# A change to a kernel

A Trainium2 kernel in raw Bass. Each change is traced through the code before it is run; then its result is given, and at the end why.

## The inputs

From the reference program:

~~~python
D_MODEL = 1024
BATCH = 1
SEQ = 512
DEPTH = 2
DEC_BATCH = 1
DEC_SEQ = 512
PAST_LEN = 128
GRID_W = 64
EPS = 1e-6
MLA_HEADS = 8
QK_NOPE = 64
QK_ROPE = 32
V_DIM = 64
Q_LORA = 256
KV_LORA = 256
ROPE_THETA = 10000.0
ATTN_BLOCK = 128
MLA_WIDTH = MLA_HEADS * V_DIM
NA_HEADS = 8
NA_DIM = 64
NA_WIN_H = 8
NA_WIN_W = 16
NA_WIDTH = NA_HEADS * NA_DIM
MIX0_WIDTH = MLA_WIDTH + NA_WIDTH
IN0_SIZES = (Q_LORA, KV_LORA, QK_ROPE, NA_WIDTH, NA_WIDTH, NA_WIDTH, MIX0_WIDTH)
IN0_WIDTH = sum(IN0_SIZES)
ML_HEADS = 4
ML_INNER = 2 * D_MODEL
ML_DIM = ML_INNER // ML_HEADS
ML_CONV = 5
QKV_BLOCK = 4
QKV_NB = ML_INNER // QKV_BLOCK
ML_CHUNK = 128
N_EVEN = (DEPTH + 1) // 2
N_ODD = DEPTH // 2
kernel_name = 'hybrid_mla_natten_mlstm_encoder'
~~~

The reference program's inputs, by name, type and shape:

~~~text
x_prompt: float32 [1, 512, 1024]
x_sample: float32 [1, 512, 1024]
c_prompt: float32 [1, 1024]
c_sample: float32 [1, 1024]
g_norm: float32 [2, 1024]
w_ada: float32 [2, 1024, 3072]
b_ada: float32 [2, 3072]
g_final: float32 [1024]
w_in0: float32 [1, 1024, 3104]
g_qlat: float32 [1, 256]
g_kvlat: float32 [1, 256]
w_uq: float32 [1, 256, 768]
w_ukv: float32 [1, 256, 1024]
na_rpb: float32 [1, 8, 15, 31]
w_out0: float32 [1, 1024, 1024]
w_in1: float32 [1, 1024, 4096]
conv_w: float32 [1, 5, 2048]
conv_b: float32 [1, 2048]
w_q: float32 [1, 512, 4, 4]
w_k: float32 [1, 512, 4, 4]
w_v: float32 [1, 512, 4, 4]
w_gate: float32 [1, 6144, 16]
b_gate: float32 [1, 16]
g_mh: float32 [1, 2048]
skip: float32 [1, 2048]
w_out1: float32 [1, 2048, 1024]
~~~

## The kernel

This version passes the check below. Parts that the changes do not touch are left out, as marked.

~~~python
from collections import namedtuple
import concourse.bass as bass
from concourse import mybir
F32 = mybir.dt.float32
F32R = mybir.dt.float32r
ALU = mybir.AluOpType
ACT = mybir.ActivationFunctionType
AX = mybir.AxisListType
P = 128
D = 1024
T = 512
G = 2
DC = D // P
TM = T // P
EPS = 1e-6
LAT = 256
HEADS = 8
NOPE, ROPE, VD = 64, 32, 64
QK = NOPE + ROPE
NA_D = 64
GRID_W = 64
ROWS = T // GRID_W
WIN_W = 16
# ... lines 24 to 26 left out
HC = IC // ML_H
ML_D = INNER // ML_H
# ... lines 29 to 42 stand in the diff
CONST_EARLY = CONST["perm"][0]
FOLD_QKV, FOLD_GATE, FOLD_BIF, FOLD_W = 0, 3 * 64, 3 * 64 + 3 * 16 * 16, 3 * 64 + 3 * 16 * 16 + 2
B_LAT, B_NAQK, B_NAV, B_KR = 0, 4, 12, 16
# ... lines 46 to 48 left out
SLOTS = 3
# ... lines 50 to 62 stand in the diff
                           " dve_h act_h n_square n_gpsimd n_tensor n_rstd fin_tensor fin_rstd fin_scale fin_out")
# ... lines 64 to 66 left out
def trunk(nc, xs, rows_in, fold_in, w_ada, blocks_in, up_q, up_kv, rpb_pad, const_in, out):
    a_rows = nc.dram_tensor("a_rows", (2 * ML_H, T), F32, kind="Internal").ap()
# ... lines 69 to 75 stand in the diff
            sems[name] = nc.alloc_semaphore(name)
        return sems[name]
# ... lines 78 to 80 left out
    def take(n, at=None):
        lo = free[0] if at is None else at
        if at is None:
            free[0] += (n + 7) // 8 * 8
        assert lo + n <= 53200, (lo, n)
        return nc.alloc_sbuf_tensor_at(f"at_{lo}_{n}", [P, n], F32, offset=arena_at + 4 * lo)[:, :]
    def chunks(ap, w):
        return ap.rearrange("p (c w) -> p c w", w=w)
    def take_r(name, n, at=None):
        lo = free[0] if at is None else at
# ... lines 91 to 95 left out
    def cst(name, rows=P):
        a, b = CONST[name]
        return const[0:rows, a:b]
    ident = cst("ident")
# ... lines 100 to 121 left out
    LAYER = free[0]
# ... lines 123 to 135 left out
    W0 = LAYER
    N0 = W0 + 12 * T
# ... lines 138 to 147 left out
    assert free[0] <= N0
    uq_r = (chunks(take_r("uq_hi", 2 * 768, at=xT_lo), 768), chunks(take_r("uq_lo", 2 * 768, at=at_uq), 768))
    ukv_r = (chunks(take_r("ukv_hi", 2 * 1024, at=xT_lo + 2 * 768), 1024), chunks(take_r("ukv_lo", 2 * 1024, at=at_ukv), 1024))
    lat_r = (chunks(take_r("lat_hi", 4 * T, at=V0 + 4 * T), T), chunks(take_r("lat_lo", 4 * T, at=at_lat), T))
# ... lines 152 to 160 stand in the diff
    sq = chunks(take(2 * T, at=W0 + 4 * T), T)
    naq = pair("naq", N0, N0 + 4 * T, n=4)
    nak = pair("nak", N0 + 8 * T, N0 + 12 * T, n=4)
    def by_token(at):
# ... lines 165 to 171 stand in the diff
    t1 = chunks(take(3 * T, at=N0 + 16 * T), T)
    qpe = chunks(take(2 * T, at=htmp_lo), T)
    navT = chunks(take(2 * T, at=htmp_lo), T)
    lsq = chunks(take(4 * T, at=N0 + 20 * T), T)
    ada_q = [take(2 * T, at=V0 + n * T) for n in (2, 9)]
    ada_rows = take(T, at=acc_lo)
    nsq = chunks(take(2 * T, at=N0 + 22 * T), T)
# ... lines 179 to 184 left out
    nmx = take(64)
    rsum = take(64)
    rinv = take(64)
# ... lines 188 to 221 left out
    def ps(n):
        return PS[n // 2][:, n % 2 * T:n % 2 * T + T]
# ... lines 224 to 233 left out
    TURN_BANK = (5, 6, 6)
# ... lines 235 to 237 left out
    def ada_part(p, k, q, n):
        col = 2 * DC * p + 4 * q
# ... lines 240 to 263 left out
    def ada_add(dve, p):
        dve.wait_ge(sem("ada_T"), p + 1)
        lo = VA["bada"][0] + 2 * DC * p
        o = mod.rearrange("p l c g -> p (l c) g")[:, 2 * DC * p:2 * DC * (p + 1)].rearrange("p (q n) g -> p q n g", q=4)
        src = ps(TURN_BANK[p]).rearrange("p (n q r) -> p q n r", n=4, q=4)[:, :, :, 0:G]
        bias = vecA[:, lo:lo + 2 * DC].rearrange("p (q n) -> p q n", q=4).unsqueeze(3).to_broadcast([P, 4, 4, G])
# ... lines 270 to 354 left out
    def p_vector(dve):
# ... lines 356 to 361 left out
        def expand(c):
            for w in range(3):
                a = Araw[:, w, c, :].unsqueeze(1).to_broadcast([P, 32, 4])
                dve.tensor_tensor(X[:, w, c, :].rearrange("p (n i) -> p n i", i=4), a, blk, ALU.mult).then_inc(sem("p_X"), 1)
# ... lines 366 to 382 left out
        ada_add(dve, 0)
# ... lines 384 to 389 stand in the diff
        def wait_split(pe, b):
            pe.wait_ge(sem("w_lo"), at("w_lo", b + 1))
        def act_split(act, b):
# ... lines 393 to 399 left out
            act.activation(whi[:, n % PAIRS, :, cols], wring[:, n % SLOTS, :, cols], ACT.Copy).then_inc(sem("w_hi"), 1)
        def dve_split(dve, b):
# ... lines 402 to 405 left out
            if b == B_KR:
                dve.tensor_tensor(whi[:, n % PAIRS, :, ROPE:2 * ROPE], wring[:, n % SLOTS, :, 0:ROPE],
                                  whi[:, n % PAIRS, :, 0:ROPE].bitcast(F32), ALU.subtract).then_inc(sem("w_lo"), 1)
# ... lines 409 to 426 left out
                pool.wait_ge(sem("sq_done"), at("sq_done", DC * (n - 1) + c + 1))
                if c == 0:
                    pool.tensor_copy(acc, sqb[:, 0]).then_inc(sem("sq_added"), 1)
                else:
                    pool.wait_ge(sem("sq_added"), at("sq_added", (DC - 1) * (n - 1) + c))
                    pool.tensor_tensor(acc, acc, sqb[:, c % 2], ALU.add).then_inc(sem("sq_added"), 1)
        def pe_mean_square(pe, n, bank, sqb):
            pe.wait_ge(sem("sq_added"), at("sq_added", (DC - 1) * n))
            pe.matmul(ps(bank), cst("ones"), acc, start=True, stop=False)
            pe.wait_ge(sem("sq_done"), at("sq_done", DC * n))
            pe.matmul(ps(bank), cst("ones"), sqb[:, (DC - 1) % 2], start=False, stop=True).then_inc(sem("ms_full"), 1)
        def dve_h(dve, n, l, h, src, splits={}, which=range(DC + 1)):
# ... lines 439 to 451 left out
        def act_h(act, n, l, h, which=range(DC)):
# ... lines 453 to 503 left out
            pe.wait_ge(sem("sq_added"), at("sq_added", (DC - 1) * 2))
            pe.matmul(ps(bank), cst("ones"), acc, start=True, stop=False)
            pe.wait_ge(sem("sq_done"), at("sq_done", DC * 2))
            pe.matmul(ps(bank), cst("ones"), sq1[:, (DC - 1) % 2], start=False, stop=True).then_inc(sem("ms_full"), 1)
        def fin_rstd(act, bank):
            act.preload_act_table(ACT.Ln)
            act.wait_ge(sem("ms_full"), at("ms_full", 2))
            act.activation(y_rstd, ps(bank), ACT.Ln, bias=cst("eps"), scale=1.0 / D).then_inc(sem("fin_ms"), 1)
            act.wait_ge(sem("fin_ms"), at("fin_ms", 1))
            act.activation(y_rstd, y_rstd, ACT.Exp, scale=-0.5).then_inc(sem("fin_rs"), 1)
        def fin_scale(dve, j):
            dve.wait_ge(sem("fin_rs"), at("fin_rs", 1))
            dve.wait_ge(sem("x_gfin"), at("x_gfin", j + 1))
            dve.tensor_tensor(xT[:, j], xT[:, j], y_rstd, ALU.mult).then_inc(sem("fin_y"), 1)
# ... lines 518 to 521 left out
        def a_sync(sp):
            def latent_weights():
                sp.dma_start(uq, up_q).then_inc(sem("up_in"), 16)
                sp.dma_start(ukv, up_kv).then_inc(sem("up_in"), 16)
# ... lines 526 to 540 stand in the diff
                        sp.wait_ge(sem("p_fold"), IC)
                    else:
                        sp.wait_ge(sem("blk_done"), B_END * g + 1)
                    latent_weights()
                if g == 0 and 5 <= b < 5 + 2 * (HEADS + 1) and b % 2:
# ... lines 546 to 555 left out
            if g == 0:
                sp.wait_ge(sem("t2_out"), at("t2_out", 16 * HEADS))
            for n in range(2):
                sp.wait_ge(sem(f"sg_out{n}"), at(f"sg_out{n}", 16 * (DC // 2)))
            stream_weights(sp, B_OUT0)
        def a_gpsimd(pool):
# ... lines 562 to 572 stand in the diff
                    pe.wait_ge(sem("rstd_done"), at("rstd_done", 1))
                pe.wait_ge(sem("a_dve" if c % 2 else "a_act"), at("a_dve" if c % 2 else "a_act", 2 + c // 2 + 1))
                if c >= 2:
                    pe.wait_ge(sem("nav_out"), at("nav_out", c - 1))
                for m in range(TM):
                    last = pe.transpose(ps(7 if c % 2 else 4)[:, m * P:(m + 1) * P],
                                        navT[:, c % 2, m * P:(m + 1) * P], ident)
                last.then_inc(sem("nav_full"), 1)
            def bank_free(b):
                if b < B_NAQK:
                    pe.wait_ge(sem("a_dve" if b % 2 else "a_act"), at("a_dve" if b % 2 else "a_act", b // 2 + 1))
                elif b < B_NAV:
                    pe.wait_ge(sem("naqk_lo"), at("naqk_lo", b - B_NAQK + 1))
                elif b < B_KR:
                    pe.wait_ge(sem("a_dve" if b % 2 else "a_act"), at("a_dve" if b % 2 else "a_act", 2 + (b - B_NAV) // 2 + 1))
# ... lines 588 to 629 left out
        def a_vector(dve):
            for b in range(B_OUT0):
                if b < B_NAQK and b % 2:
                    dve.wait_ge(sem("blk_done"), at("blk_done", b + 1))
                    dve.tensor_copy(lat[:, b], ps(b % 4)).then_inc(sem("a_dve"), 1)
                if b == B_NAV + 3:
                    for n, rs in enumerate((lrs[:, 0], lrs[:, 1])):
                        dve.wait_ge(sem("lat_rstd"), at("lat_rstd", n + 1))
                        for c in range(2):
                            dve.scalar_tensor_tensor(lat[:, 2 * n + c], lat[:, 2 * n + c],
                                                     va("gkv" if n else "gq", c), rs, ALU.mult, ALU.mult)\
# ... lines 641 to 654 stand in the diff
                dve_split(dve, b + PAIRS)
                if B_GATE + 1 <= b < B_GATE + 5:
                    for e in range(2):
                        n = b - B_GATE - 1 + 4 * e
                        dve.wait_ge(sem("up_hi"), at("up_hi", 2 * (b - B_GATE - 1) + e + 1))
                        dve.tensor_tensor(up_pieces[n][2], up_pieces[n][0], up_pieces[n][1].bitcast(F32), ALU.subtract)\
                            .then_inc(sem("up_lo"), 1)
# ... lines 662 to 672 left out
        def a_scalar(act):
# ... lines 674 to 677 left out
            for b in range(B_OUT0):
                if b == 3 and g:
                    groups[g - 1].fin_rstd(act, FIN_BANK)
                if b == B_NAQK + 2:
                    for c in range(4):
                        act.wait_ge(sem("a_dve" if c % 2 else "a_act"), at("a_dve" if c % 2 else "a_act", c // 2 + 1))
                        act.activation(lsq[:, c], lat[:, c], ACT.Square).then_inc(sem("lat_sq"), 1)
                if b == B_NAV:
# ... lines 686 to 689 left out
                    for n in range(2):
                        act.wait_ge(sem("lat_ln"), at("lat_ln", n + 1))
                        act.activation(lrs[:, n], lnl[:, n], ACT.Exp, scale=-0.5).then_inc(sem("lat_rstd"), 1)
                if b < B_NAQK and b % 2 == 0:
                    act.wait_ge(sem("blk_done"), at("blk_done", b + 1))
                    act.activation(lat[:, b], ps(b % 4), ACT.Copy).then_inc(sem("a_act"), 1)
                if B_NAQK <= b < B_NAV:
# ... lines 697 to 708 stand in the diff
                if b >= B_GATE:
# ... lines 710 to 728 left out
                        act.activation(up_pieces[n][1], up_pieces[n][0], ACT.Copy).then_inc(sem("up_hi"), 1)
        QS = QK ** -0.5
        J_KR, J_QPE, J_QN, J_QR, J_KN, J_END = 0, 1, 3, 7, 9, 13
        def b_bank(n):
            return ps((n + 4) % 8 if n < 8 else n - 8)
        def b_scalar(act):
# ... lines 735 to 743 left out
            for h in range(4, HEADS):
                lo = 32 * (h % 4)
# ... lines 746 to 753 left out
        def b_vector(dve):
            if g == 0:
                dve.wait_ge(sem("const_in"), 16)
                dve.wait_ge(sem("t2_out"), 16 * HEADS)
# ... lines 758 to 760 left out
            dve.tensor_tensor(t0[0:ROPE, 2], b_bank(J_KR)[ROPE:2 * ROPE], cst("cos")[ROPE:2 * ROPE], ALU.mult).then_inc(sem("b_kt"), 1)
            dve.tensor_tensor(t1[0:ROPE, 2], b_bank(J_KR)[0:ROPE], cst("sin", ROPE), ALU.mult).then_inc(sem("b_t1"), 1)
# ... lines 763 to 765 left out
            for k in range(2):
                dve.wait_ge(sem("b_full"), at("b_full", J_QR + k + 1))
                dve.tensor_tensor(t1[:, k], b_bank(J_QR + k), cst("sin"), ALU.mult).then_inc(sem("b_t1"), 1)
# ... lines 769 to 772 left out
                else:
                    for h in range(4):
                        lo = 32 * h
# ... lines 776 to 786 left out
                pool.tensor_tensor(t0[:, k], qpe[:, k], cst("cos"), ALU.mult).then_inc(sem("b_t0"), 1)
# ... lines 788 to 791 left out
        def b_tensor(pe):
            pe.wait_ge(sem("up_lo"), at("up_lo", 8))
            if g == 0:
                pe.wait_ge(sem("const_in"), 16)
            for n in range(J_END):
# ... lines 797 to 809 left out
                elif J_QR <= n < J_KN:
                    pe.wait_ge(sem("b_act"), at("b_act", n - J_QR + 1))
                    last = pe.matmul(o, cst("perm"), qpe[:, n - J_QR], start=True, stop=True)
                else:
                    w, lo, c = (uq_r, 512 + (n - J_QPE) * P, 0) if n < J_QN else (uq_r, (n - J_QN) * P, 0) if n < J_QR \
                        else (ukv_r, (n - J_KN) * P, 2)
                    for k in range(2):
# ... lines 817 to 836 stand in the diff
                sp.dma_start(sg0[:, c % 2], sg_kept[c]).then_inc(sem(f"sg_in{c % 2}"), 16)
            sp.wait_ge(sem("b_rs"), at("b_rs", 1))
            for c in range(2):
# ... lines 840 to 854 stand in the diff
                    pe.wait_ge(sem("b_v"), at("b_v", m - 1))
                tok = slice(m * P, (m + 1) * P)
# ... lines 857 to 860 left out
            def score_pair(j):
                u, half = attention_pair(j)
                if j == 0:
                    pe.wait_ge(sem("b_qr"), at("b_qr", 4))
                    pe.wait_ge(sem("b_kpes"), at("b_kpes", HEADS - 1))
                    pe.wait_ge(sem("b_act"), at("b_act", 2 + HEADS))
# ... lines 867 to 874 left out
                if j >= 2:
                    pe.wait_ge(sem("c_exp"), at("c_exp", j - 1))
# ... lines 877 to 880 left out
                last.then_inc(sem("c_s"), 1)
            def score_quad(j):
                u, half = attention_pair(j)
                n = (u - HEADS) // 2
                if j == MLA_END:
# ... lines 886 to 900 stand in the diff
                    if j == 0:
                        pe.wait_ge(sem("b_kn_act"), at("b_kn_act", 4))
                    if j >= 1:
                        pe.wait_ge(sem("c_pd" if q else "c_pa"), at("c_pd" if q else "c_pa", j))
# ... lines 905 to 911 stand in the diff
                n = u // 2
                if j == 1:
# ... lines 914 to 928 stand in the diff
                if i < MLA_END:
                    score_pair(i)
                    if i < TM:
                        latent_values(i)
                elif i < HALVES and i % 2 == 0:
# ... lines 934 to 947 left out
        def c_vector(dve):
            def lo_o(c):
# ... lines 950 to 962 stand in the diff
                    if u < HEADS:
                        dve.tensor_reduce(nmx[:, 2 * i:2 * i + 2], ps2(i % 2).rearrange("p (e t) -> p e t", e=2), AX.X,
# ... lines 965 to 984 stand in the diff
                    if j >= 4:
                        dve.wait_ge(sem("c_pv"), at("c_pv", j - 3))
# ... lines 987 to 994 stand in the diff
                    act.wait_ge(sem("b_vf"), at("b_vf", i + 1))
                    act.activation(vmla[:, i], ps(V_BANK[i]).rearrange("p (h d) -> p h d", d=VD), ACT.Copy).then_inc(sem("b_v"), 1)
                if LT <= i < HALVES + LT:
                    j = i - LT
                    act.wait_ge(sem("c_t"), at("c_t", 2 * j + 1))
                    if j >= 4:
                        act.wait_ge(sem("c_pv"), at("c_pv", j - 3))
                    act.activation(PT[j % 4][:, 0:T], ps(4), ACT.Copy).then_inc(sem("c_pa"), 1)
                if i < HALVES:
                    u = attention_pair(i)[0]
                    act.wait_ge(sem("c_max"), at("c_max", i + 1))
                    if i == 3:
# ... lines 1007 to 1029 stand in the diff
            b = B_OUT0 + j
            if k == 0:
                wait_split(pe, b)
                if j == 0:
                    pe.wait_ge(sem("c_max"), at("c_max", HALVES))
                if j >= 4:
                    pe.wait_ge(sem("x_upd"), at("x_upd", j - 3))
            if j < 2:
                pe.wait_ge(sem("d_o"), at("d_o", k + 1))
# ... lines 1039 to 1082 left out
                    act.wait_ge(sem("sq_added"), at("sq_added", j - 1))
                act.activation(sq[:, j % 2], xT[:, j], ACT.Square).then_inc(sem("sq_done"), 1)
# ... lines 1085 to 1089 left out
        E_BANK, GATE_BANK = 4, 7
# ... lines 1091 to 1095 left out
                    pe.wait_ge(sem("e_conv"), at("e_conv", TAPS * (c - 2)))
# ... lines 1097 to 1136 left out
            act.wait_ge(sem("e_conv"), at("e_conv", TAPS * (c + 1)))
            act.activation(xc[:, c], yconv[:, c % 2], ACT.Silu, bias=va("convb", c)).then_inc(sem("e_xc"), 1)
        def dve_up(dve):
# ... lines 1140 to 1147 left out
            for c in range(IC):
                src, y = up_bank(c), yconv[:, c % 2]
# ... lines 1150 to 1152 left out
                    dve.wait_ge(sem("e_xc"), at("e_xc", c - 1))
                dve.tensor_scalar(y, src, vb("convw", 2 * IC + c), None, ALU.mult).then_inc(sem("e_conv"), 1)
                for n, t in enumerate((0, 1, 3, 4)):
                    d = t - 2
                    lo, hi = max(0, -d), T - max(0, d)
                    dve.wait_ge(sem("e_conv"), at("e_conv", TAPS * c + n + 1))
                    dve.scalar_tensor_tensor(y[:, lo:hi], src[:, lo + d:hi + d], vb("convw", t * IC + c),
                                             y[:, lo:hi], ALU.mult, ALU.add).then_inc(sem("e_conv"), 1)
# ... lines 1161 to 1163 left out
            pe.wait_ge(sem("e_xc"), at("e_xc", c0 + 2))
# ... lines 1165 to 1174 left out
            pe.matmul(ps(GATE_BANK)[0:40], cst("sel"), gate_part, start=True, stop=True).then_inc(sem("f_pe"), 1)
# ... lines 1176 to 1193 left out
                        sp.wait_ge(sem("u_z"), at("u_z", n - 1))
# ... lines 1195 to 1230 left out
        def e_gpsimd(pool):
            def split_x(h, c):
                n = h * HC + c
                pool.wait_ge(sem("e_xc"), at("e_xc", n + 1))
# ... lines 1235 to 1240 left out
            def masked(h):
# ... lines 1242 to 1244 left out
                for d in range(2):
                    mask = cst("dmf" if d else "dmb").unsqueeze(1).to_broadcast([P, TM, P])
# ... lines 1247 to 1262 left out
                    pool.tensor_tensor(xc[:, n], xc[:, n], sz[:, n % 2], ALU.mult).then_inc(sem("u_z"), 1)
# ... lines 1264 to 1295 left out
                    pe.wait_ge(sem("e_conv"), at("e_conv", TAPS * (IC + c - 4)))
# ... lines 1297 to 1309 left out
                    pe.wait_ge(sem("e_xc"), at("e_xc", n + 1))
# ... lines 1311 to 1384 left out
                    pe.wait_ge(sem("u_lo"), at("u_lo", c + 1))
# ... lines 1386 to 1427 left out
        def e_scalar(act):
# ... lines 1429 to 1463 left out
                    act.wait_ge(sem("u_z"), at("u_z", n + 1))
                    act.activation(u_H[0][:, n], xc[:, n], ACT.Copy).then_inc(sem("u_hi"), 1)
# ... lines 1466 to 1524 left out
            for b in range(B_TAIL + 1, B_END):
# ... lines 1526 to 1539 left out
                j, half = out1_block(b)
# ... lines 1541 to 1543 left out
                        act.wait_ge(sem("sq_added"), at("sq_added", (DC - 1) + j - 1))
                    act.activation(sq1[:, j % 2], xT[:, j], ACT.Square).then_inc(sem("sq_done"), 1)
                    act.wait_ge(sem("sq_done"), at("sq_done", DC + j + 1))
                    act.activation(xT[:, j], xT[:, j], ACT.Copy, scale=va("gfin", j)).then_inc(sem("x_gfin"), 1)
        def e_vector(dve):
# ... lines 1549 to 1580 left out
            def gate_columns():
                dve.wait_ge(sem("f_pe"), at("f_pe", 3))
                src = ps(GATE_BANK)[:, 0:64].rearrange("p (m k r) -> p m k r", m=4, k=2)
# ... lines 1584 to 1595 left out
            def weights(h, i):
# ... lines 1597 to 1600 left out
                for d in range(2):
                    lo, hi = reach(d, i)
# ... lines 1603 to 1613 left out
                lo, hi = i * P, (i + 1) * P
# ... lines 1615 to 1620 left out
            def stats(h, m):
                dve.wait_ge(sem("g_num"), at("g_num", 4 * h + m + 1))
                link(dve.bn_stats(bnst[:, 6 * m:6 * m + 6], ps(4 + m)))
                if h > 0:
                    dve.wait_ge(sem("g_rs"), at("g_rs", 4 * (h - 1) + m + 1))
                dve.bn_aggr(mv[:, m], bnst[:, 6 * m:6 * m + 6]).then_inc(sem("g_mv"), 1)
# ... lines 1627 to 1629 left out
                    dve.wait_ge(sem("u_hi"), at("u_hi", n + 1))
                    dve.tensor_tensor(u_H[1][:, n], xc[:, n], u_H[0][:, n].bitcast(F32), ALU.subtract)\
                        .then_inc(sem("u_lo"), 1)
# ... lines 1633 to 1699 left out
            for b in range(B_TAIL + 2, B_END):
# ... lines 1701 to 1706 left out
                j, half = out1_block(b)
# ... lines 1708 to 1752 left out
def constants():
    import numpy as np
    c = np.zeros((P, CONST_W), np.float32)
    def put(name, v, rows=P):
        a, b = CONST[name]
        c[0:rows, a:b] = v
    put("ident", np.eye(P))
    perm = np.zeros((P, P))
# ... lines 1761 to 1765 left out
    put("krsum", np.concatenate([np.tile(perm[0:ROPE, 0:ROPE], (2, 1)), np.tile(np.eye(ROPE), (2, 1))], axis=1), 2 * ROPE)
    put("ones", 1.0)
    inv = (np.float32(1.0) / (np.float32(10000.0) ** (np.arange(0, ROPE, 2, dtype=np.float32) / np.float32(ROPE)))).astype(np.float32)
    ang = (np.arange(T, dtype=np.float32)[:, None] * inv[None, :]).astype(np.float32)
    put("cos", np.tile(np.cos(ang).T, (8, 1)))
    put("sin", np.tile(np.sin(ang).T, (8, 1)))
# ... lines 1772 to 1780 stand in the diff
    put("eps", EPS)
    put("one", 1.0)
    put("mhalf", -0.5)
    sel = np.zeros((P, 40), np.float32)
# ... lines 1785 to 1791 left out
def vectors(a):
    import numpy as np
    rows = np.zeros((2 * P, P), np.float32)
    def put(at, v):
        v = v.reshape(-1, P)
        rows[at:at + len(v)] = v
    put(0, a["c_prompt"])
    put(8, a["c_sample"])
    for tile, name, key in ((VA, "gn", "g_norm"), (VA, "bada", "b_ada"), (VA, "gfin", "g_final"), (VA, "gq", "g_qlat"),
                            (VA, "gkv", "g_kvlat"), (VA, "convb", "conv_b"), (VB, "convw", "conv_w"), (VB, "gmh", "g_mh"),
                            (VB, "skip", "skip")):
        put((P if tile is VB else 0) + tile[name][0], a[key])
    return rows
def blocks(w_in0, w_out0, w_in1, w_out1):
# ... lines 1806 to 1809 left out
    for b in range(B_END):
# ... lines 1811 to 1826 left out
        else:
            j, half = out1_block(b)
# ... lines 1829 to 1835 left out
def folded(a):
    import numpy as np
    c = np.zeros((P, FOLD_W), np.float32)
    for w, key in enumerate(("w_q", "w_k", "w_v")):
        c[:, FOLD_QKV + 64 * w:FOLD_QKV + 64 * (w + 1)] = a[key][0].reshape(IC, P, 4).transpose(1, 0, 2).reshape(P, 64)
    c[:, FOLD_GATE:FOLD_BIF] = a["w_gate"][0].reshape(3 * IC, P, 16).transpose(1, 0, 2).reshape(P, 3 * IC * 16)
    c[0:8, FOLD_BIF:FOLD_W] = a["b_gate"][0].reshape(2, 2, 4).transpose(0, 2, 1).reshape(8, 2)
# ... lines 1843 to 1851 stand in the diff
    import concourse.bacc as bacc
    from concourse.bass_utils import run_bass_kernel_spmd
    a = {k: np.asarray(v) for k, v in inputs.items()}
    arrays = {
        "xs": np.stack([a[k][0].T.reshape(DC, P, T).transpose(1, 0, 2) for k in ("x_prompt", "x_sample")]),
# ... lines 1857 to 1869 left out
~~~

## The check

Each version is built for the chip and then run in the instruction-level simulator with its race detector on. The run must end, and the outputs must be finite and agree with the reference within bounds. A version can fail by a data race, a semaphore race, a deadlock, NaN or inf, wrong values, a read of memory that it has not written, or a refusal by the build. The simulator fills memory that was never written with NaN and refuses most reads of bytes that still belong to an earlier tile.

## Change 1, to the kernel above

~~~diff
--- before.py
+++ after.py
@@ -29,14 +29,14 @@
 TAPS = 5
 NEG = -1e30
 RPB_R, RPB_C = 15, 31
-PADW = 128
-BANDS = 14
+HALF_W = GRID_W // 8
+BLK_W = GRID_W // TM
 VA = dict(c=(0, 16), gn=(16, 32), bada=(32, 80), gfin=(80, 88), gq=(88, 90), gkv=(90, 92), convb=(92, 108))
 VB = dict(convw=(0, 80), gmh=(80, 96), skip=(96, 112))
 CONST = {}
 _at = 0
 for _n, _w in (("ident", P), ("blk", 32), ("ones", P), ("mf", 1), ("mb", 1), ("eps", 1), ("one", 1), ("mhalf", 1), ("pad", 3),
-               ("perm", P), ("cos", T), ("sin", T), ("dmf", P), ("dmb", P), ("band", GRID_W), ("sel", 40), ("krsum", 2 * ROPE)):
+               ("perm", P), ("cos", T), ("sin", T), ("dmf", P), ("dmb", P), ("band", 2 * BLK_W), ("edge", 2), ("sel", 40), ("krsum", 2 * ROPE)):
     CONST[_n] = (_at, _at + _w)
     _at += _w
 CONST_W = _at
@@ -50,13 +50,13 @@
 PAIRS = 2
 PER_GROUP = dict(
     a_act=4, a_dve=4, b_act=10, b_full=13, b_kn=4, b_kn_act=4, b_kpe=1, b_kpes=7, b_qr=4, b_qr_act=4, b_rs=1, b_kt=1, b_t0=2, b_t1=3, b_v=4, b_vf=4, blk_done=81,
-    c_exp=32, c_max=32, c_nrm=32, c_pa=32, c_pd=32, c_pv=32, c_ri=32, c_s=32, c_t=64, d_hi=8, d_o=8, d_tmp=8, e_conv=80, e_xc=16,
+    c_exp=24, c_max=24, c_nrm=24, c_pa=24, c_pd=24, c_pv=24, c_ri=24, c_s=24, c_t=48, d_hi=8, d_o=8, d_tmp=8, e_conv=80, e_xc=16,
     e_xm=16, f_colc=2, f_dve=9, f_pe=3, f_row=4, f_sc=4, fin_ms=1, fin_rs=1, fin_y=8, g_Am=8, g_D=56, g_P=32, g_Pn=16,
     g_ab=128, g_ar=16, g_dve=80, g_fac=32, g_hn=16, g_kf=16, g_kh=16, g_kk=16, g_mv=16, g_num=16, g_ph=16, g_pt=16, g_rs=16,
     g_s=16, g_skx=16, g_t=16, g_tr=16, g_u=16, g_v=16, g_vf=16, g_vh=16, g_xh=16, g_xs=16, h_hi=16, h_lo=16, h_scaled=16,
     kr_done=1, lat_ln=2, lat_ms=2, lat_ready=4, lat_rstd=2, lat_sq=4, ln_done=1, ms_full=2, naqk_hi=8, naqk_lo=8, nav_full=4, nav_out=4,
     nx_add=7, nx_ln=1, nx_ms=1, nx_sq=8, rstd_done=2, sg_done=8, sg_in0=64, sg_in1=64, sg_out0=64, sg_out1=64, shl=2,
-    sq_added=14, sq_done=16, t2_band=8, t2_in0=64, t2_in1=64, t2_out=128, t2_raw0=128, t2_raw1=128, up_hi=8, up_lo=8, u_hi=16, u_lo=16, u_z=16,
+    sq_added=14, sq_done=16, t2_band=8, t2_in0=48, t2_in1=48, t2_in2=32, t2_out=128, t2_raw0=64, t2_raw1=64, up_hi=8, up_lo=8, u_hi=16, u_lo=16, u_z=16,
     up_in=32, w_lo=81, x_back=16, x_gfin=8, x_out=16, x_upd=16, y_hi=8, y_lo=8, z_bias=1, z_in0=128, z_in1=128, z_norm=2,
     z_out0=128, z_out1=128, z_sg=16)
 Group = namedtuple("Group", "a_sync a_gpsimd a_tensor a_scalar a_vector e_sync e_gpsimd e_tensor e_scalar e_vector act_split dve_split stream_weights"
@@ -69,7 +69,7 @@
     z_kept = nc.dram_tensor("z_kept", (IC, P, T), F32, kind="Internal").ap()
     sg_kept = nc.dram_tensor("sg_kept", (DC, P, T), F32, kind="Internal").ap()
     x_kept = nc.dram_tensor("x_kept", (P, DC * T), F32, kind="Internal").ap()
-    t2_masked = nc.dram_tensor("t2_masked", (HEADS, P, BANDS * GRID_W), F32, kind="Internal").ap()
+    t2_masked = nc.dram_tensor("t2_masked", (HEADS, P, T), F32, kind="Internal").ap()
     sems = {}
     def sem(name):
         if name not in sems:
@@ -152,9 +152,8 @@
     up_pieces = [(w[:, k], w_r[0][:, k], w_r[1][:, k]) for w, w_r in ((uq, uq_r), (ukv, ukv_r)) for k in range(2)]
     up_pieces += [(lat[:, c], lat_r[0][:, c], lat_r[1][:, c]) for c in range(4)]
     Pt = take(8 * T, at=W0).rearrange("p (s u t) -> p s u t", s=4, t=T)
-    T2 = chunks(take(2 * 896, at=W0 + 8 * T), 896)
+    T2 = chunks(take(3 * T, at=W0 + 8 * T), T)
     PT = [take(2 * T, at=at) for at in (V0 + 4 * T, V0 + 6 * T, N0 + 16 * T, N0 + 18 * T)]
-    assert W0 + 8 * T + 2 * 896 <= N0
     sg_new = chunks(take(2 * T, at=V0), T)
     sg0 = chunks(take(2 * T, at=htmp_lo), T)
     otmp = [take(T, at=rstd_lo), take(T, at=acc_lo)]
@@ -165,7 +164,8 @@
         return take(4 * T, at=at).rearrange("p (m h d) -> p m h d", m=TM, h=HEADS)
     nav = by_token(N0 + 20 * T)
     vmla = by_token(V0)
-    T2raw = chunks(take(2 * 896, at=N0 + 16 * T), 896)
+    T2raw = chunks(take(T, at=N0 + 16 * T), T // 2)
+    T2new = chunks(take(2 * T, at=N0 + 17 * T), T)
     qcat = chunks(take(8 * T, at=Q0), T)
     kcat = chunks(take(8 * T, at=K0), T)
     t0 = chunks(take(3 * T, at=V0), T)
@@ -384,6 +384,32 @@
         dve.wait_ge(sem("mod_set"), 3)
         dve.wait_ge(sem("rstd_done"), 1)
         groups[0].dve_h(dve, 0, 0, h_A, xT, splits={1: 0, 2: 1})
+    def by_col(ap):
+        return ap.rearrange("p (r c) -> p r c", c=GRID_W)
+    def query_cols(ap, i):
+        if i == TM - 1:
+            return by_col(ap).rearrange("p r (u c) -> p r u c", c=HALF_W)[:, :, 0:8:7]
+        return by_col(ap)[:, :, BLK_W * i + HALF_W:BLK_W * (i + 1) + HALF_W]
+    def key_cols(ap, i):
+        v = by_col(ap).rearrange("p r (v c) -> p v r c", c=BLK_W)
+        return v[:, 0:TM:TM - 1] if i == TM - 1 else v[:, i:i + 2]
+    def by_block(ap):
+        return ap.rearrange("p (v r c) -> p r v c", v=TM, c=BLK_W)
+    def in_blocks(ap):
+        return by_col(ap).rearrange("p r (v c) -> p r v c", c=BLK_W)
+    def query_sources(ap):
+        return by_col(ap)[:, :, HALF_W:GRID_W - HALF_W].rearrange("p r (i c) -> p r i c", c=BLK_W), query_cols(ap, TM - 1)
+    def query_parts(ap):
+        return ap[:, 0:T - P].rearrange("p (i r c) -> p r i c", r=ROWS, c=BLK_W), \
+            ap[:, T - P:T].rearrange("p (r u c) -> p r u c", r=ROWS, c=HALF_W)
+    def source_pieces(ap):
+        x = by_col(ap)
+        return [x[:, :, BLK_W * i + HALF_W:BLK_W * (i + 1) + HALF_W] for i in range(TM - 1)] + [x[:, :, 0:HALF_W], x[:, :, GRID_W - HALF_W:GRID_W]]
+    def query_pieces(ap):
+        x = [ap[:, i * P:(i + 1) * P].rearrange("p (r c) -> p r c", c=BLK_W) for i in range(TM)]
+        return x[:TM - 1] + [x[TM - 1][:, :, 0:HALF_W], x[TM - 1][:, :, HALF_W:BLK_W]]
+    def stats(j):
+        return slice(2 * j, 2 * j + 2) if j < 2 * HEADS else slice(4 * j - 4 * HEADS, 4 * j - 4 * HEADS + 4)
     def group(g):
         def at(name, n):
             return PER_GROUP[name] * g + n
@@ -526,15 +552,13 @@
             def bias_tables(h):
                 if h < HEADS:
                     if h >= 2:
-                        sp.wait_ge(sem("t2_out"), at("t2_out", 16 * (h - 1)))
-                    for rr in range(2):
-                        src = bass.AP(tensor=rpb_pad.tensor, offset=h * RPB_R * PADW + (1 - rr) * PADW,
-                                      ap=[[1, GRID_W], [PADW, BANDS], [1, GRID_W]])
-                        sp.dma_start(T2raw[64 * rr:64 * rr + 64, h % 2].rearrange("p (e k) -> p e k", k=GRID_W), src)\
-                            .then_inc(sem(f"t2_raw{h % 2}"), 16)
+                        sp.wait_ge(sem("t2_band"), at("t2_band", h - 1))
+                    src = bass.AP(tensor=rpb_pad.tensor, offset=h * BLK_W * RPB_R * 2 * BLK_W,
+                                  ap=[[2 * BLK_W, ROWS], [RPB_R * 2 * BLK_W, BLK_W], [1, T // 2]])
+                    sp.dma_start(T2raw[:, h % 2], src).then_inc(sem(f"t2_raw{h % 2}"), 16)
                 if h >= 1:
                     sp.wait_ge(sem("t2_band"), at("t2_band", h))
-                    sp.dma_start(t2_masked[h - 1], T2raw[:, (h - 1) % 2]).then_inc(sem("t2_out"), 16)
+                    sp.dma_start(t2_masked[h - 1], T2new[:, (h - 1) % 2]).then_inc(sem("t2_out"), 16)
             for b in range(B_OUT0):
                 if b == 1:
                     if g == 0:
@@ -562,11 +586,20 @@
             if g:
                 return
             pool.wait_ge(sem("const_in"), 16)
-            band = cst("band").unsqueeze(1).to_broadcast([P, BANDS, GRID_W])
+            parts = [P, 2, ROWS, BLK_W]
+            band = cst("band").rearrange("p (b c) -> p b c", b=2).unsqueeze(2).to_broadcast(parts)
+            edge = cst("edge").unsqueeze(2).unsqueeze(3).to_broadcast(parts)
             for h in range(HEADS):
-                pool.wait_ge(sem(f"t2_raw{h % 2}"), at(f"t2_raw{h % 2}", 32 * (h // 2 + 1)))
-                t = T2raw[:, h % 2].rearrange("p (e k) -> p e k", k=GRID_W)
-                pool.tensor_tensor(t, t, band, ALU.add).then_inc(sem("t2_band"), 1)
+                pool.wait_ge(sem(f"t2_raw{h % 2}"), at(f"t2_raw{h % 2}", 16 * (h // 2 + 1)))
+                if h >= 2:
+                    pool.wait_ge(sem("t2_out"), at("t2_out", 16 * (h - 1)))
+                t = T2raw[:, h % 2, ::-1].rearrange("p (k w) -> p k w", w=2 * BLK_W)
+                near = t.rearrange("p k (b c) -> p b k c", b=2)
+                wrap = t[:, :, HALF_W:HALF_W + BLK_W].unsqueeze(1).to_broadcast(parts)
+                for o, v, mask in ((0, near, band), (T // 2, wrap, edge)):
+                    new = T2new[:, h % 2, o:o + T // 2].rearrange("p (b k c) -> p b k c", b=2, c=BLK_W)
+                    last = pool.tensor_tensor(new, v, mask, ALU.add)
+                last.then_inc(sem("t2_band"), 1)
         def a_tensor(pe):
             def token_major(c):
                 if c == 0:
@@ -641,14 +674,15 @@
                                 .then_inc(sem("lat_ready"), 1)
                 if B_NAV <= b < B_KR and b % 2:
                     dve.wait_ge(sem("blk_done"), at("blk_done", b + 1))
-                    dve.tensor_copy(navT[:, (b - B_NAV) % 2], ps(b % 4)).then_inc(sem("a_dve"), 1)
+                    dve.tensor_copy(by_block(navT[:, (b - B_NAV) % 2]), in_blocks(ps(b % 4))).then_inc(sem("a_dve"), 1)
                 if B_NAQK <= b < B_NAV:
                     n = b - B_NAQK
                     dve.wait_ge(sem("naqk_hi"), at("naqk_hi", n + 1))
                     o = (naq if n < 4 else nak)
                     if n < 4:
-                        dve.scalar_tensor_tensor(naq[1][:, n], ps(b % 4), NA_D ** -0.5, naq[0][:, n].bitcast(F32),
-                                                 ALU.mult, ALU.subtract).then_inc(sem("naqk_lo"), 1)
+                        for lo, hi, scores in zip(query_pieces(naq[1][:, n]), query_pieces(naq[0][:, n].bitcast(F32)), source_pieces(ps(b % 4))):
+                            last = dve.scalar_tensor_tensor(lo, scores, NA_D ** -0.5, hi, ALU.mult, ALU.subtract)
+                        last.then_inc(sem("naqk_lo"), 1)
                     else:
                         dve.tensor_tensor(nak[1][:, n - 4], ps(b % 4), nak[0][:, n - 4].bitcast(F32), ALU.subtract)\
                             .then_inc(sem("naqk_lo"), 1)
@@ -697,12 +731,14 @@
                     n = b - B_NAQK
                     act.wait_ge(sem("blk_done"), at("blk_done", b + 1))
                     if n < 4:
-                        act.activation(naq[0][:, n], ps(b % 4), ACT.Copy, scale=NA_D ** -0.5).then_inc(sem("naqk_hi"), 1)
+                        for hi, scores in zip(query_parts(naq[0][:, n]), query_sources(ps(b % 4))):
+                            last = act.activation(hi, scores, ACT.Copy, scale=NA_D ** -0.5)
+                        last.then_inc(sem("naqk_hi"), 1)
                     else:
                         act.activation(nak[0][:, n - 4], ps(b % 4), ACT.Copy).then_inc(sem("naqk_hi"), 1)
                 if B_NAV <= b < B_KR and b % 2 == 0:
                     act.wait_ge(sem("blk_done"), at("blk_done", b + 1))
-                    act.activation(navT[:, (b - B_NAV) % 2], ps(b % 4), ACT.Copy).then_inc(sem("a_act"), 1)
+                    act.activation(by_block(navT[:, (b - B_NAV) % 2]), in_blocks(ps(b % 4)), ACT.Copy).then_inc(sem("a_act"), 1)
                 if b == B_KR:
                     act.wait_ge(sem("blk_done"), at("blk_done", b + 1))
                     act.activation(kr[0:2 * ROPE], ps(b % 4)[0:2 * ROPE], ACT.Copy).then_inc(sem("kr_done"), 1)
@@ -817,20 +853,23 @@
                         last = three(pe, o, (w[0][:, k, lo:lo + P], w[1][:, k, lo:lo + P]), (lat_r[0][:, c + k], lat_r[1][:, c + k]),
                                      k == 0, k == 1)
                 last.then_inc(sem("b_full"), 1)
-        HALVES = 2 * HEADS * 2
+        HALVES = 2 * HEADS + HEADS
         def attention_pair(j):
+            if j >= MLA_END:
+                return HEADS + j - MLA_END, 0
             quad, e = divmod(j, 2)
             return 2 * (quad // 2) + e, quad % 2
         LT, LV, LO = 3, 4, 5
-        MLA_END = HALVES // 2
+        MLA_END = 2 * HEADS
+        GATED = (8, 12, 16, 20, 22, 24, 26, 28)
         def s_bank(j):
             return 2 * (j % 2)
         V_BANK = (6, 7, 6, 7)
         def c_sync(sp):
             def bias(h):
-                if h >= 2:
-                    sp.wait_ge(sem("c_max"), at("c_max", MLA_END + 4 * ((h - 2) // 2) + 2 + h % 2 + 1))
-                sp.dma_start(T2[:, h % 2], t2_masked[h]).then_inc(sem(f"t2_in{h % 2}"), 16)
+                if h >= 3:
+                    sp.wait_ge(sem("c_max"), at("c_max", MLA_END + h - 2))
+                sp.dma_start(T2[:, h % 3], t2_masked[h]).then_inc(sem(f"t2_in{h % 3}"), 16)
             def gate(c):
                 if c >= 2:
                     sp.wait_ge(sem("d_tmp"), at("d_tmp", c - 1))
@@ -840,15 +879,17 @@
                 gate(c)
             sp.wait_ge(sem("b_full"), at("b_full", J_END))
             sp.wait_ge(sem("b_v"), at("b_v", TM))
-            for h in range(2):
+            for h in range(3):
                 bias(h)
             sp.dma_start(xT, xs[g]).then_inc(sem("xT_in"), 16)
             for c in range(2, 5):
                 gate(c)
-            for h in range(2, HEADS):
+            for h in range(3, 7):
                 bias(h)
-                if h % 2:
-                    gate(5 + (h - 3) // 2)
+            gate(5)
+            bias(7)
+            gate(6)
+            gate(7)
         def c_tensor(pe):
             def latent_values(m):
                 if m >= 2:
@@ -886,15 +927,16 @@
                     pe.wait_ge(sem("c_exp"), at("c_exp", j))
                 else:
                     pe.wait_ge(sem("c_max"), at("c_max", j))
-                for m in range(2):
-                    col = (2 * half + m) * P
+                for m in range(TM):
                     for s, (a, b) in enumerate(((0, 0), (0, 1), (1, 0))):
                         for e in range(2):
                             r = 64 * e
-                            last = pe.matmul(ps(s_bank(j + e) + m), naq[a][r:r + 64, n, col:col + P], nak[b][r:r + 64, n],
-                                             start=(s == 0), stop=(s == 2))
-                            if m == 1 and s == 2:
+                            o = ps(s_bank(j + e) + m // 2)[:, 2 * P * (m % 2):2 * P * (m % 2 + 1)]
+                            last = pe.matmul(o.rearrange("p (b r c) -> p b r c", b=2, c=BLK_W), naq[a][r:r + 64, n, m * P:(m + 1) * P],
+                                             key_cols(nak[b][r:r + 64, n], m), start=(s == 0), stop=(s == 2))
+                            if m == TM - 1 and s == 2:
                                 last.then_inc(sem("c_s"), 1)
+            NEAR = ((3, 0), (0, 0)), ((1, 1), (2, 0)), ((0, 1), (1, 0)), ((2, 1), (3, 1))
             def turn(j):
                 pe.wait_ge(sem("c_nrm"), at("c_nrm", j + 1))
                 for q in range(2):
@@ -905,7 +947,8 @@
                     for s in (2 * q, 2 * q + 1):
                         for e in range(2):
                             col = 2 * P * (s % 2) + P * e
-                            last = pe.transpose(ps(4 + q)[:, col:col + P], Pt[:, j % 4, e, s * P:(s + 1) * P], ident)
+                            m, k = (e, s) if j < MLA_END else (NEAR[s][e][0] // 2, 2 * (NEAR[s][e][0] % 2) + NEAR[s][e][1])
+                            last = pe.transpose(ps(4 + q)[:, col:col + P], Pt[:, j % 4, m, k * P:(k + 1) * P], ident)
                     last.then_inc(sem("c_t"), 1)
             def values_of_two(j):
                 u, half = attention_pair(j)
@@ -914,15 +957,32 @@
                     pe.wait_ge(sem("b_v"), at("b_v", TM))
                 if half == 0 and n >= 2:
                     pe.wait_ge(sem("d_tmp"), at("d_tmp", n - 1))
-                v = vmla if u < HEADS else nav
                 pe.wait_ge(sem("c_pa"), at("c_pa", j + 1))
+                if u >= HEADS:
+                    near_values(j, n)
+                    return
                 for s in range(TM):
                     if s == 2:
                         pe.wait_ge(sem("c_pd"), at("c_pd", j + 1))
                     for e in range(2):
                         last = pe.matmul(ps(6 + n % 2)[64 * e:64 * e + 64, 2 * P * half:2 * P * half + 2 * P],
-                                         v[:, s, (2 * n + e) % HEADS], PT[(j - 1 + e) % 4][:, 2 * P * s:2 * P * s + 2 * P],
+                                         vmla[:, s, 2 * n + e], PT[(j - 1 + e) % 4][:, 2 * P * s:2 * P * s + 2 * P],
                                          start=(s == 0), stop=(s == TM - 1))
+                        if s == TM - 1:
+                            last.then_inc(sem("c_pv"), 1)
+            def near_values(j, n):
+                for s, v in enumerate((0, 2, 1, 3)):
+                    if s == 2:
+                        pe.wait_ge(sem("c_pd"), at("c_pd", j + 1))
+                    for e in range(2):
+                        o = ps(6 + n % 2)[64 * e:64 * e + 64]
+                        w = nav[:, v, (2 * n + e) % HEADS]
+                        if v % 3:
+                            parts = [(by_col(o)[:, :, BLK_W * v - HALF_W:BLK_W * v + 3 * HALF_W].rearrange("p r (i c) -> p i r c", c=BLK_W), 0, 2)]
+                        else:
+                            parts = [(query_cols(o, NEAR[s][k][0]), k, k + 1) for k in range(2)]
+                        for q, lo, hi in parts:
+                            last = pe.matmul(q, w, PT[(j - 1 + e) % 4][:, 2 * P * s + P * lo:2 * P * s + P * hi], start=(s < 2), stop=(s >= 2))
                         if s == TM - 1:
                             last.then_inc(sem("c_pv"), 1)
             for i in range(HALVES + LV):
@@ -950,13 +1010,13 @@
                 dve.wait_ge(sem("d_hi"), at("d_hi", c + 1))
                 dve.tensor_tensor(o_D[1][:, c], otmp[c % 2], o_D[0][:, c].bitcast(F32), ALU.subtract).then_inc(sem("d_o"), 1)
             for i in range(HALVES + 7):
-                if i >= 8 and i % 4 == 0:
-                    c = i // 4 - 2
-                    dve.wait_ge(sem("c_pv"), at("c_pv", 4 * c + 4))
+                if i in GATED:
+                    c = GATED.index(i)
+                    dve.wait_ge(sem("c_pv"), at("c_pv", i - LV))
                     dve.wait_ge(sem(f"sg_in{c % 2}"), at(f"sg_in{c % 2}", 16 * (c // 2 + 1)))
                     dve.tensor_tensor(otmp[c % 2], ps(6 + c % 2), sg0[:, c % 2], ALU.mult).then_inc(sem("d_tmp"), 1)
-                if i >= 10 and i % 4 == 2:
-                    lo_o(i // 4 - 2)
+                if i - 2 in GATED:
+                    lo_o(GATED.index(i - 2))
                 if i < HALVES:
                     u, half = attention_pair(i)
                     dve.wait_ge(sem("c_s"), at("c_s", i + 1))
@@ -965,20 +1025,19 @@
                                           ALU.max, negate=True).then_inc(sem("c_max"), 1)
                     else:
                         h = u - HEADS
-                        if half == 0:
-                            dve.wait_ge(sem(f"t2_in{h % 2}"), at(f"t2_in{h % 2}", 16 * (h // 2 + 1)))
+                        dve.wait_ge(sem(f"t2_in{h % 3}"), at(f"t2_in{h % 3}", 16 * (h // 3 + 1)))
                         dve.wait_ge(sem("c_t"), at("c_t", 2 * (i - 3)))
-                        for e in range(2):
-                            col = 6 - 2 * (2 * half + e)
-                            bias = T2[:, h % 2].rearrange("p (e k) -> p e k", k=GRID_W)[:, col:col + ROWS, ::-1]
-                            last = dve.tensor_tensor_reduce(chunks(Pt[:, i % 4, e], GRID_W),
-                                                            chunks(ps(s_bank(i) + e), GRID_W), bias, -1.0, 3.0e38,
-                                                            ALU.add, ALU.min, nmx[:, 2 * i + e:2 * i + e + 1])
+                        for m in range(TM):
+                            lo, wrap = 2 * P * (m % 2), 2 * P * (m // (TM - 1))
+                            n = stats(i).start + m
+                            last = dve.tensor_tensor_reduce(Pt[:, i % 4, m // 2, lo:lo + 2 * P], ps(s_bank(i) + m // 2)[:, lo:lo + 2 * P],
+                                                            T2[:, h % 3, wrap:wrap + 2 * P], -1.0, 3.0e38,
+                                                            ALU.add, ALU.min, nmx[:, n:n + 1])
                         last.then_inc(sem("c_max"), 1)
                 if 1 <= i < HALVES + 1:
                     j = i - 1
                     dve.wait_ge(sem("c_exp"), at("c_exp", j + 1))
-                    dve.reciprocal(rinv[:, 2 * j:2 * j + 2], rsum[:, 2 * j:2 * j + 2]).then_inc(sem("c_ri"), 1)
+                    dve.reciprocal(rinv[:, stats(j)], rsum[:, stats(j)]).then_inc(sem("c_ri"), 1)
                 if LT <= i < HALVES + LT:
                     j = i - LT
                     dve.wait_ge(sem("c_t"), at("c_t", 2 * j + 2))
@@ -987,8 +1046,8 @@
                     dve.tensor_copy(PT[j % 4][:, T:2 * T], ps(5)).then_inc(sem("c_pd"), 1)
         def c_scalar(act):
             for i in range(HALVES + LO + 1):
-                if i >= 9 and i % 4 == 1:
-                    c = i // 4 - 2
+                if i - 1 in GATED:
+                    c = GATED.index(i - 1)
                     act.wait_ge(sem("d_tmp"), at("d_tmp", c + 1))
                     act.activation(o_D[0][:, c], otmp[c % 2], ACT.Copy).then_inc(sem("d_hi"), 1)
                 if i < TM:
@@ -1007,23 +1066,23 @@
                         act.wait_ge(sem("b_vf"), at("b_vf", TM))
                     if i >= 4:
                         act.wait_ge(sem("c_t"), at("c_t", 2 * (i - 3)))
-                    for e in range(2):
-                        n = 2 * i + e
+                    for m, n in enumerate(range(stats(i).start, stats(i).stop)):
                         if u < HEADS:
-                            last = act.activation(Pt[:, i % 4, e], ps(s_bank(i) + e), ACT.Exp, bias=nmx[:, n:n + 1],
+                            last = act.activation(Pt[:, i % 4, m], ps(s_bank(i) + m), ACT.Exp, bias=nmx[:, n:n + 1],
                                                   accum_out=rsum[:, n:n + 1])
                         else:
-                            last = act.activation(Pt[:, i % 4, e], Pt[:, i % 4, e], ACT.Exp, bias=nmx[:, n:n + 1],
-                                                  scale=-1.0, accum_out=rsum[:, n:n + 1])
+                            near = Pt[:, i % 4, m // 2, 2 * P * (m % 2):2 * P * (m % 2 + 1)]
+                            last = act.activation(near, near, ACT.Exp, bias=nmx[:, n:n + 1], scale=-1.0, accum_out=rsum[:, n:n + 1])
                     last.then_inc(sem("c_exp"), 1)
         def c_gpsimd(pool):
             for j in range(HALVES):
                 if j == 0:
                     pool.wait_ge(sem("b_kpes"), at("b_kpes", HEADS - 1))
                 pool.wait_ge(sem("c_ri"), at("c_ri", j + 1))
-                for e in range(2):
-                    n = 2 * j + e
-                    last = pool.tensor_scalar(Pt[:, j % 4, e], Pt[:, j % 4, e], rinv[:, n:n + 1], 1.0, ALU.mult, ALU.mult)
+                w = T if j < MLA_END else T // 2
+                for m, n in enumerate(range(stats(j).start, stats(j).stop)):
+                    p = chunks(Pt[:, j % 4].rearrange("p u t -> p (u t)"), w)[:, m]
+                    last = pool.tensor_scalar(p, p, rinv[:, n:n + 1], 1.0, ALU.mult, ALU.mult)
                 last.then_inc(sem("c_nrm"), 1)
         MS_BANK, Z_BANK = 7, 0
         def out0(pe, j, k):
@@ -1772,9 +1831,9 @@
     s, t = np.arange(P)[:, None], np.arange(P)[None, :]
     put("dmf", np.where(t < s, -NEG, 0.0))
     put("dmb", np.where(t > s, -NEG, 0.0))
-    col, key = np.arange(P)[:, None] % GRID_W, np.arange(GRID_W)[None, ::-1]
-    lo = np.clip(col - WIN_W // 2, 0, GRID_W - WIN_W)
-    put("band", np.where((key >= lo) & (key < lo + WIN_W), 0.0, NEG))
+    col, key = np.arange(P)[:, None] % BLK_W, np.arange(2 * BLK_W)[None, :]
+    put("band", np.where((key >= col) & (key < col + WIN_W), 0.0, NEG))
+    put("edge", np.where(col // HALF_W == np.arange(2)[None, :], 0.0, NEG))
     put("blk", (np.arange(P)[:, None] // 4 == np.arange(32)[None, :]).astype(np.float32))
     put("mf", (np.arange(P)[:, None] < 4).astype(np.float32))
     put("mb", (np.arange(P)[:, None] >= 4).astype(np.float32))
@@ -1843,9 +1902,11 @@
     return c
 def padded(rpb):
     import numpy as np
-    c = np.zeros((HEADS * RPB_R, PADW), np.float32)
-    lo = GRID_W - WIN_W
-    c[:, lo:lo + RPB_C] = rpb.reshape(HEADS * RPB_R, RPB_C)[:, ::-1]
+    c = np.zeros((HEADS, BLK_W, RPB_R, 2 * BLK_W), np.float32)
+    flipped = np.zeros((HEADS, RPB_R, 3 * BLK_W), np.float32)
+    flipped[:, :, HALF_W:HALF_W + RPB_C] = rpb.reshape(HEADS, RPB_R, RPB_C)[:, ::-1, ::-1]
+    for k in range(BLK_W):
+        c[:, k] = flipped[:, :, k:k + 2 * BLK_W]
     return c
 def kernel(**inputs):
     import numpy as np
~~~

### Trace

1. Hunks in order.
 - Constants: `HALF_W`=8, `BLK_W`=16, `band` 32 wide, new `edge` 2.
 - `PER_GROUP`: c_* become 24 (c_t 48), t2_in0/1/2 = 48/48/32, t2_raw = 64.
 - `t2_masked` is [8,128,512]; `T2` has three slots; `T2raw` is 2x256, `T2new` 2x512.
 - View helpers and `stats`.
 - `bias_tables` and the Pool mask loop: t2_raw, t2_band, t2_out.
 - `navT` and `naq` are written in column-block order.
 - `HALVES`=24, `MLA_END`=16, `GATED`; `c_sync` order.
 - `score_quad` writes banks 0-3; `turn` uses banks 4-5 with `NEAR`; `near_values` uses banks 6-7.
 - DVE, ACT and Pool softmax loops; `constants`; `padded`.

2. Space. `T2` covers W0+8T..11T, below N0=W0+12T. `T2raw` covers N0+16T..17T and `T2new` N0+17T..19T, inside the old `T2raw` span (1792 words, to N0+19.5T). `t1` overlaps both, and `dve.wait_ge(sem("t2_out"), 16 * HEADS)` stands before its group 0 use. No new bytes are taken.

3. Is the bias table right? The load puts at partition (r,c), x the value `flipped[r+x//32, c+x%32]`, and flipped[R,x] = rpb[14-R, 38-x]. Reversing all 256 gives rpb[7+k-r, 7+w-c]. For query column 16i+8+c and key 16i+w, the relative column plus 15 is w-c+7, which matches. For the wrap block, w=c'+8 gives c'-c+15, right on both edges. The band [c,c+16) matches the window, and `edge` picks key block 0 for c<8 and block 3 otherwise. The operands have three free dimensions, within the three 3-D patterns that the Trainium skill's DVE operand page gives for that layout.

4. Table semaphores. SP trip h waits `t2_band` h-1, loads raw h, waits `t2_band` h, then issues out(h-1). Pool at head h waits `t2_out` 16(h-1). At h=2 Pool needs 16, from out(0). Can out(1) contribute? SP issues out(1) after t2_band 2, and no SP wait shown requires out(0) to have landed. Before the change, SP itself waited on t2_out before going on. Now out(0) and out(1) can both be in flight, and their increments share one semaphore. The Trainium skill's DMA page says that same-queue DMAs do not complete in order and warns of exactly this sharing. So Pool could overwrite `T2new[:, 0]` early. This is a possible semaphore race. In time, two weight blocks separate the two stores, and the lines of `stream_weights` are left out.

5. Block layouts. `by_block` writes (v r c) from (r v c), 4x8x16. `query_parts` takes 3x8x16 for the first 384 and 8x2x8 for the last 128, and the source shapes match. `query_pieces` and `source_pieces` pair as blocks 0,1,2 then columns 0-7 and 56-63. The DVE subtraction therefore meets the same elements as the ACT rounding.

6. Scores. At j=16, n=0, e=0 writes banks 0,1 and e=1 writes banks 2,3. In a bank, m=0 finishes its three products before m=1 starts, so the clearing by m=1 harms nothing. The rows of heads 0 and 1 use different banks, so row tiles do not collide. `c_s` gets two increments per quad. At j=18 `c_max` 18 frees all four banks; at j=16 `c_exp` 16 does.

7. Softmax. `stats(15)`=30..32, `stats(16)`=32..36, `stats(23)`=60..64, inside 64. DVE reads bank m//2, columns 256(m%2), with T2 offset 0 for m<3 and 256 for m=3. ACT and Pool use the same quarter of Pt. Slot reuse in `T2`: bias(3) waits c_max 17, after head 0; bias(7) waits 21, after head 4. Totals are 3, 3 and 2 loads, as declared.

8. Gates. `GATED` minus LV gives c_pv 4,8,12,16,18,20,22,24. Head pair n=4 finishes in call j=17 with c_pv 18, and n=7 with 24. PE reaches values(17) at i=21, before DVE needs it at 22. For n=5, PE waits d_tmp 4, issued at DVE i=20. SP gate(5) waits d_tmp 4, bias(7) c_max 21, gate(7) d_tmp 6 at DVE i=24, needed at 28. The last ACT trip is 29 and the last DVE trip 30, both inside their ranges. No cycle appears.

9. `turn` and `NEAR`. s=0 holds key block 0 for queries m=3 and m=0; s=1 holds key block 2 for m=1 and m=2; s=2 holds key block 1 for m=0 and m=1; s=3 holds key block 3 for m=2 and m=3. This agrees with v in (0,2,1,3). Output columns for v=1 are 8..39 and for v=2 are 24..55, also right. The flat moving operand has the same element count as the multi-dimensional output; whether the builder wants equal shapes is not shown.

10. Do the accumulation flags hold? `near_values` passes `start=(s < 2), stop=(s >= 2)`, and every output is in the one bank `ps(6 + n % 2)`, on the 64 partitions of e. Following e=0, n=4, bank 6:
 - s=0, k=0: start, writes columns of m=3, bits set there.
 - s=0, k=1: start, clears the whole bank for these quadrants, writes m=0; only m=0 bits are set.
 - s=1: start, clears again, writes m=1 and m=2; only those bits are set.
 - s=2: no start, writes m=0 and m=1. The m=1 columns add. The m=0 bits are clear, so key block 1 overwrites the partial sum of key block 0.
 - s=3: m=2 adds; m=3 bits are clear, so key block 3 overwrites key block 0.

 The Trainium skill's PSUM page states this: the first-matmul flag clears bits over the 2 KiB bank times the written quadrants, and a later unflagged matmul overwrites where the bit is clear. e=1 lies in other quadrants and suffers the same on its own.

11. How large is the loss? For m=0 (columns 8..23) the window spans key blocks 0 and 1, and the block 0 share is lost. For m=3, query columns 0..7 have weights only in key block 0; the overwrite by block 3 gives them zero. Columns 56..63 stay right. So image columns 0..7 lose their whole neighbourhood output and 8..23 part of it, for every head and both groups. Values stay finite, since overwritten data was valid.

12. Weighing. The flag fault occurs on every schedule and changes a large share of the attention output. The t2_out sharing comes earlier in the program but depends on two stores overlapping, or on a detector that judges possible orders. Forecast: the run should end with finite outputs that miss the reference, with the semaphore race as the main alternative.

Verdict before the run: it gives wrong values (chance of passing: 6 in 100).

### Result

The version failed with a semaphore race.

~~~text
SemaphoreRace: Pool (I-904) waits for semaphore $124 t2_out >= 16, which can be met by SP (I-225) (incremented it to 16) and also by SP (I-236) (incremented it to 32): on hardware the wait may pass after either.
~~~

## Trying a fix

Step 4 found this race: I-225 and I-236 are likely the stores of `T2new` slots 0 and 1, both able to meet Pool's `t2_out >= 16`. SP must see earlier stores land before issuing another. Step 10's flag fault, hidden behind it, is mended too by completing each query block's sum.

~~~diff
--- before.py
+++ after.py
@@ -559,4 +559,6 @@
                 if h >= 1:
                     sp.wait_ge(sem("t2_band"), at("t2_band", h))
+                    if h >= 2:
+                        sp.wait_ge(sem("t2_out"), at("t2_out", 16 * (h - 1)))
                     sp.dma_start(t2_masked[h - 1], T2new[:, (h - 1) % 2]).then_inc(sem("t2_out"), 16)
             for b in range(B_OUT0):
@@ -972,18 +974,14 @@
                             last.then_inc(sem("c_pv"), 1)
             def near_values(j, n):
-                for s, v in enumerate((0, 2, 1, 3)):
-                    if s == 2:
-                        pe.wait_ge(sem("c_pd"), at("c_pd", j + 1))
-                    for e in range(2):
-                        o = ps(6 + n % 2)[64 * e:64 * e + 64]
-                        w = nav[:, v, (2 * n + e) % HEADS]
-                        if v % 3:
-                            parts = [(by_col(o)[:, :, BLK_W * v - HALF_W:BLK_W * v + 3 * HALF_W].rearrange("p r (i c) -> p i r c", c=BLK_W), 0, 2)]
-                        else:
-                            parts = [(query_cols(o, NEAR[s][k][0]), k, k + 1) for k in range(2)]
-                        for q, lo, hi in parts:
-                            last = pe.matmul(q, w, PT[(j - 1 + e) % 4][:, 2 * P * s + P * lo:2 * P * s + P * hi], start=(s < 2), stop=(s >= 2))
-                        if s == TM - 1:
-                            last.then_inc(sem("c_pv"), 1)
+                pe.wait_ge(sem("c_pd"), at("c_pd", j + 1))
+                for m in range(TM):
+                    terms = [(s, k) for s in range(TM) for k in range(2) if NEAR[s][k][0] == m]
+                    for a, (s, k) in enumerate(terms):
+                        col = 2 * P * s + P * k
+                        for e in range(2):
+                            last = pe.matmul(query_cols(ps(6 + n % 2)[64 * e:64 * e + 64], m), nav[:, (0, 2, 1, 3)[s], (2 * n + e) % HEADS],
+                                             PT[(j - 1 + e) % 4][:, col:col + P], start=(a == 0), stop=(a == 1))
+                            if m == TM - 1 and a == 1:
+                                last.then_inc(sem("c_pv"), 1)
             for i in range(HALVES + LV):
                 if i < MLA_END:
~~~

Each later `t2_out` increment now follows the full count of the earlier stores, so Pool's wait has one meaning. The new SP wait names stores already issued, so it adds no cycle. Each query block gets its two products in succession, so a later start clears only finished sums; `c_pv` still rises twice per call. The `c_pd` wait only moves up. The main remaining risks are view shapes the builder may refuse and faults the race hid. Chance of passing: 77 in 100.

The patched version passed the check.

The run confirms that the two mends together pass the check; on a chip the patched version was not run. The `t2_out` part cures the race, and gives up overlap between two stores. "SP must see earlier stores land before issuing another" is too strong: one semaphore for each `T2new` slot would also do. The order in `near_values`, 16 products per call instead of 12, and all behind `c_pd`, was not tested alone.

## Why change 1 failed

A wait for a count is sound if every other increment of that semaphore is ordered after the wait, or after the increments that it counts. The Trainium skill's DMA page gives the reason: partial increments of two DMAs in flight can add up to 16 before the first has landed. Before the change SP itself waited for `t2_out` 16(h-1) ahead of every store but the first and the last. On a chip Pool could rewrite `T2new[:, 0]` while it is being read, spoiling `t2_masked[0]`.

The trace in hindsight. Step 4 found the exact pair, then weakened it with "In time, two weight blocks separate the two stores". Elapsed time is no order, and the printed `bias_tables` has no wait that makes one. Step 12 then ranked the race second as something that "depends on two stores overlapping, or on a detector that judges possible orders". The second half of that phrase describes this check, yet the forecast was a finite wrong result. The detector asks which increments can meet a wait, and this wait stands in phase A, long before `near_values`.

Step 10 holds against the skill's PSUM page: `start=(s < 2)` clears bits of partial sums still open in the bank. Step 11 is wrong for one column: the window of image column 8 is keys 0 to 15, all in key block 0, so that column too loses its whole neighbourhood output and not a part. The failing run never showed this, and its effect was not run alone. The patched version finishes the two products of one query block before the next block's start, so that a start clears only the bits of finished sums and leaves their data.

To carry over. When a change moves the wait for a DMA from the issuing engine to the engine that reuses the buffer, check that the next DMA on the same semaphore is issued only after that wait is met, or only after the DMAs that the wait counts have landed. Distance in time between the two DMAs does not count as order.
